# Weight-quadrant sums of the first up-projection group: separate result tiles, earlier loads, and reordered sum steps around the end of the output projection

A Trainium2 kernel in Tile, reviewed for correctness before it was run.

## The reference

~~~python
import math
import jax, jax.numpy as jnp
from jax import lax
import numpy as np
D_MODEL = 2048
BATCH = 1
SEQ = 512
DEPTH = 1
DEC_BATCH = 8
DEC_SEQ = 1
PAST_LEN = 4096
PAGE_SIZE = 128
HEAD_DIM = 64
D_MIX = D_MODEL
D_ATTN = D_MIX // 2
D_CONV = D_MIX - D_ATTN
N_HEADS = D_ATTN // HEAD_DIM
CONV_GROUPS = D_CONV // HEAD_DIM
CONV_WIDTH = 3
D_FF = 4 * D_MODEL
DILATED_CONFIGS = ((128, 1), (512, 4), (2048, 16))
ATTN_WINDOW = max(w for w, _ in DILATED_CONFIGS)
N_BUCKETS = 32
MAX_DISTANCE = 2048
Q_BLOCK = 128
EPS = 1e-6
ATTN_SCALE = HEAD_DIM ** -0.5
D_IN = 3 * D_ATTN + 3 * D_CONV
kernel_name = "hymba_dilated_swa_shortconv_decoder_step"
def _rmsnorm(x, g):
    xf = x.astype(jnp.float32)
    y = xf * lax.rsqrt(jnp.mean(xf * xf, axis=-1, keepdims=True) + EPS)
    return (y * g.astype(jnp.float32)).astype(x.dtype)
def _t5_bucket(dist):
    n_exact = N_BUCKETS // 2
    large = n_exact + (np.log(np.maximum(dist, 1) / n_exact) / np.log(MAX_DISTANCE / n_exact)
                       * (N_BUCKETS - n_exact)).astype(np.int32)
    large = np.minimum(large, N_BUCKETS - 1)
    return np.where(dist < n_exact, dist, large).astype(np.int32)
def _branch_biases(rel_bias):
    return [rel_bias[_t5_bucket(np.arange(w // d + 1) * d)] for w, d in DILATED_CONFIGS]
def _dilated_branch_prompt(q, k, v, bias_k, dil):
    b, s, h, e = q.shape
    nw = bias_k.shape[0] - 1
    L = s // dil
    bq = math.gcd(L, Q_BLOCK)
    nblk = L // bq
    pad = ((0, 0), (nw, 0), (0, 0), (0, 0), (0, 0))
    qb = q.reshape(b, nblk, bq, dil, h, e)
    kp = jnp.pad(k.reshape(b, L, dil, h, e), pad)
    vp = jnp.pad(v.reshape(b, L, dil, h, e), pad)
    idx = np.arange(nblk)[:, None] * bq + np.arange(bq + nw)[None, :]
    kb = kp[:, idx]
    vb = vp[:, idx]
    logits = jnp.einsum('bnqrhe,bnkrhe->bnrhqk', qb, kb).astype(jnp.float32) * ATTN_SCALE
    rel = np.arange(bq)[:, None] - np.arange(bq + nw)[None, :] + nw
    valid = ((rel >= 0) & (rel <= nw))[None] & ((idx - nw) >= 0)[:, None, :]
    bias = bias_k[np.clip(rel, 0, nw)].transpose(2, 0, 1).astype(jnp.float32)
    logits = jnp.where(valid[None, :, None, None], logits + bias[None, None, None], -jnp.inf)
    m = jnp.max(logits, axis=-1)
    p = jnp.exp(logits - m[..., None])
    den = jnp.sum(p, axis=-1)
    o = jnp.einsum('bnrhqk,bnkrhe->bnqrhe', p, vb.astype(jnp.float32)).reshape(b, s, h, e)
    m = m.transpose(0, 1, 4, 2, 3).reshape(b, s, h)
    den = den.transpose(0, 1, 4, 2, 3).reshape(b, s, h)
    return o, m, den
def _dilated_branch_sample(q, kcat, vcat, bias_k, dil):
    b, t, h, e = q.shape
    wb = kcat.shape[1] - t
    nk = bias_k.shape[0]
    j = wb + np.arange(t)[:, None] - np.arange(nk)[None, :] * dil
    valid = j >= 0
    jc = np.maximum(j, 0)
    kg = kcat[:, jc]
    vg = vcat[:, jc]
    logits = jnp.einsum('bthe,btkhe->bhtk', q, kg).astype(jnp.float32) * ATTN_SCALE
    logits = logits + bias_k.T.astype(jnp.float32)[None, :, None, :]
    logits = jnp.where(valid[None, None], logits, -jnp.inf)
    m = jnp.max(logits, axis=-1)
    p = jnp.exp(logits - m[..., None])
    den = jnp.sum(p, axis=-1)
    o = jnp.einsum('bhtk,btkhe->bthe', p, vg.astype(jnp.float32))
    return o, m.transpose(0, 2, 1), den.transpose(0, 2, 1)
def _combine_branches(branches):
    ms = jnp.stack([br[1] for br in branches], axis=0)
    mmax = jnp.max(ms, axis=0)
    num = 0.0
    den = 0.0
    for o_c, m_c, d_c in branches:
        w = jnp.exp(m_c - mmax)
        num = num + w[..., None] * o_c
        den = den + w * d_c
    return num / den[..., None]
def _mixer_inputs(x, g_norm, w_in, q_g, k_g):
    b, s, _ = x.shape
    h = _rmsnorm(x, g_norm)
    proj = jnp.einsum('bsd,dc->bsc', h, w_in)
    cuts = [D_ATTN, 2 * D_ATTN, 3 * D_ATTN, 3 * D_ATTN + D_CONV, 3 * D_ATTN + 2 * D_CONV]
    q, k, v, vc, gate_b, gate_c = jnp.split(proj, cuts, axis=-1)
    q = _rmsnorm(q.reshape(b, s, N_HEADS, HEAD_DIM), q_g)
    k = _rmsnorm(k.reshape(b, s, N_HEADS, HEAD_DIM), k_g)
    v = v.reshape(b, s, N_HEADS, HEAD_DIM)
    u = gate_c * vc
    return q, k, v, u, gate_b
def _depthwise_conv(ucat, w, t):
    y = w[0] * ucat[:, 0:t]
    for i in range(1, CONV_WIDTH):
        y = y + w[i] * ucat[:, i:i + t]
    return y
def _mixer_output(o_attn, y_conv, gate_b, attn_g, conv_g, w_out):
    b, s = o_attn.shape[:2]
    oa = _rmsnorm(o_attn.reshape(b, s, D_ATTN).astype(y_conv.dtype), attn_g)
    oc = _rmsnorm(gate_b * y_conv, conv_g)
    return jnp.einsum('bsc,cd->bsd', jnp.concatenate([oa, oc], axis=-1), w_out)
def _mlp(x, g, w_up, w_down):
    h = _rmsnorm(x, g)
    a = jnp.square(jax.nn.relu(jnp.einsum('bsd,df->bsf', h, w_up)))
    return jnp.einsum('bsf,fd->bsd', a, w_down)
def setup_inputs(seed: int = 0) -> dict:
    key = jax.random.key(seed)
    ks = jax.random.split(key, 17)
    wb = min(ATTN_WINDOW, PAST_LEN)
    f32 = jnp.float32
    def nrm(k, shape, scale=1.0):
        return jax.random.normal(k, shape, f32) * scale
    return {
        "x_prompt": nrm(ks[0], (BATCH, SEQ, D_MODEL)),
        "x_sample": nrm(ks[1], (DEC_BATCH, DEC_SEQ, D_MODEL)),
        "state_attn_k": nrm(ks[2], (DEPTH, DEC_BATCH, wb, N_HEADS, HEAD_DIM)),
        "state_attn_v": nrm(ks[3], (DEPTH, DEC_BATCH, wb, N_HEADS, HEAD_DIM)),
        "state_conv": nrm(ks[4], (DEPTH, DEC_BATCH, CONV_WIDTH - 1, D_CONV)),
        "rel_bias": nrm(ks[5], (N_BUCKETS, N_HEADS), 0.5),
        "norm_mix": 1.0 + nrm(ks[6], (DEPTH, D_MODEL), 0.05),
        "w_in": nrm(ks[7], (DEPTH, D_MODEL, D_IN), D_MODEL ** -0.5),
        "q_norm": 1.0 + nrm(ks[8], (DEPTH, HEAD_DIM), 0.05),
        "k_norm": 1.0 + nrm(ks[9], (DEPTH, HEAD_DIM), 0.05),
        "conv_w": nrm(ks[10], (DEPTH, CONV_WIDTH, D_CONV), CONV_WIDTH ** -0.5),
        "attn_out_norm": 1.0 + nrm(ks[11], (DEPTH, D_ATTN), 0.05),
        "conv_out_norm": 1.0 + nrm(ks[12], (DEPTH, D_CONV), 0.05),
        "w_out": nrm(ks[13], (DEPTH, D_MIX, D_MODEL), D_MIX ** -0.5),
        "norm_mlp": 1.0 + nrm(ks[14], (DEPTH, D_MODEL), 0.05),
        "w_up": nrm(ks[15], (DEPTH, D_MODEL, D_FF), D_MODEL ** -0.5),
        "w_down": nrm(ks[16], (DEPTH, D_FF, D_MODEL), 0.8 * D_FF ** -0.5),
    }
def reference(x_prompt, x_sample, state_attn_k, state_attn_v, state_conv, rel_bias,
              norm_mix, w_in, q_norm, k_norm, conv_w, attn_out_norm, conv_out_norm,
              w_out, norm_mlp, w_up, w_down):
    biases = _branch_biases(rel_bias)
    s_p = x_prompt.shape[1]
    t_s = x_sample.shape[1]
    pw = min(ATTN_WINDOW, s_p)
    wb = state_attn_k.shape[2]
    xp, xs = x_prompt, x_sample
    kp_new, vp_new, cp_new, ks_new, vs_new, cs_new = [], [], [], [], [], []
    for l in range(DEPTH):
        q, k, v, u, gb = _mixer_inputs(xp, norm_mix[l], w_in[l], q_norm[l], k_norm[l])
        o = _combine_branches([_dilated_branch_prompt(q, k, v, bias_c, d)
                               for bias_c, (_, d) in zip(biases, DILATED_CONFIGS)])
        ucat = jnp.pad(u, ((0, 0), (CONV_WIDTH - 1, 0), (0, 0)))
        yc = _depthwise_conv(ucat, conv_w[l], s_p)
        xp = xp + _mixer_output(o, yc, gb, attn_out_norm[l], conv_out_norm[l], w_out[l])
        xp = xp + _mlp(xp, norm_mlp[l], w_up[l], w_down[l])
        kp_new.append(k[:, s_p - pw:])
        vp_new.append(v[:, s_p - pw:])
        cp_new.append(u[:, s_p - (CONV_WIDTH - 1):])
        q, k, v, u, gb = _mixer_inputs(xs, norm_mix[l], w_in[l], q_norm[l], k_norm[l])
        kcat = jnp.concatenate([state_attn_k[l].astype(k.dtype), k], axis=1)
        vcat = jnp.concatenate([state_attn_v[l].astype(v.dtype), v], axis=1)
        o = _combine_branches([_dilated_branch_sample(q, kcat, vcat, bias_c, d)
                               for bias_c, (_, d) in zip(biases, DILATED_CONFIGS)])
        ucat = jnp.concatenate([state_conv[l].astype(u.dtype), u], axis=1)
        yc = _depthwise_conv(ucat, conv_w[l], t_s)
        xs = xs + _mixer_output(o, yc, gb, attn_out_norm[l], conv_out_norm[l], w_out[l])
        xs = xs + _mlp(xs, norm_mlp[l], w_up[l], w_down[l])
        ks_new.append(kcat[:, t_s:t_s + wb])
        vs_new.append(vcat[:, t_s:t_s + wb])
        cs_new.append(ucat[:, t_s:])
    return (xp, xs, jnp.stack(kp_new), jnp.stack(vp_new), jnp.stack(cp_new),
            jnp.stack(ks_new), jnp.stack(vs_new), jnp.stack(cs_new))
_drawn_inputs = setup_inputs
def setup_inputs(seed=0):
    import zlib
    import numpy as np
    out = dict(_drawn_inputs(seed))
    spreads = {}
    factors = {}
    for name, (base, spread) in spreads.items():
        noise = np.random.default_rng([zlib.crc32(name.encode()), seed]).standard_normal(out[name].shape)
        drawn = base * np.exp(spread * noise) if base else spread * noise
        out[name] = __import__('jax').numpy.asarray(drawn.astype(out[name].dtype))
    for name, factor in factors.items():
        out[name] = (out[name] * factor).astype(out[name].dtype)
    return out
~~~

## The kernel before

This version passed the check below.

Parts that the change does not touch are left out, as marked.

~~~python
import math
from collections import deque
from functools import partial
from itertools import chain
from contextlib import ExitStack
import numpy as np
import concourse.bass as bass
import concourse.tile as tile
from concourse import mybir
from concourse._compat import with_exitstack
import concourse._compat as _compat
def _warn_once_fixed(msg, *args, **kwargs):
    kwargs.pop("level", None)
    pass
_compat.warn_once_per_call_stack = _warn_once_fixed
_compat.log.warn_once_per_call_stack = _warn_once_fixed
try:
    import concourse.bass as _b
    _b.log.warn_once_per_call_stack = _warn_once_fixed
except Exception:
    pass
F32 = mybir.dt.float32
F32R = mybir.dt.float32r
AF = mybir.ActivationFunctionType
OP = mybir.AluOpType
AX = mybir.AxisListType
D = 2048
SEQ = 512
NB = 8
TOK = SEQ + NB
HT = TOK // 2
H = 16
E = 64
DA = H * E
FF = 8192
WB = 2048
KT = D // 128
EPS = 1e-6
NEG = -1e30
N_BUCKETS = 32
CONFIGS = ((128, 1), (512, 4), (2048, 16))
LN_EXP_SET = 6
# ... lines 43 to 45 left out
GROUPS = ((1920, 1, 128), (1536, 4, 96), (0, 16, 96))
NP = (128, 97, 96)
GOFF = (0, 128, 225)
NKEY = 321
def _buckets(dist):
# ... lines 51 to 54 left out
    large = np.minimum(large, N_BUCKETS - 1)
    return np.where(dist < n_exact, dist, large).astype(np.int32)
def _count(d):
    return sum(1 for w, s in CONFIGS if d >= 0 and d <= w and d % s == 0)
def _dist_constants(dists):
    oh = np.zeros((N_BUCKETS, len(dists)), np.float32)
    lc = np.full((len(dists),), NEG, np.float32)
    bk = _buckets(np.maximum(dists, 0))
    for i, d in enumerate(dists):
        n = _count(d)
        if n:
            oh[bk[i], i] = 1.0
            lc[i] = math.log(n)
    return oh, lc
@with_exitstack
def hymba_kernel(ctx, tc, xT, wi, wo, wu, wd, state_k, state_v, sconv, relb, relrep, ohp, lcp, ohd, lcd,
                 gains, qkg, convw, yT, okT, ovT, ocp, oks, ovs, ocs):
    nc = tc.nc
    V, S, P, T, SP = nc.vector, nc.scalar, nc.gpsimd, nc.tensor, nc.sync
    cst = ctx.enter_context(tc.tile_pool(name="cst", bufs=1))
    sl = ctx.enter_context(tc.tile_pool(name="sl", bufs=3))
    wk = ctx.enter_context(tc.tile_pool(name="wk", bufs=1))
    dr = ctx.enter_context(tc.tile_pool(name="dr", bufs=1, space=bass.MemoryType.DRAM))
    p1 = ctx.enter_context(tc.tile_pool(name="p1", bufs=2, space=bass.MemoryType.PSUM))
    p2_scope = ExitStack()
    p2 = p2_scope.enter_context(tc.tile_pool(name="p2", bufs=2, space=bass.MemoryType.PSUM))
# ... lines 81 to 83 left out
    def wt(shape=(128, 2, HT), name="w"):
        return wk.tile(list(shape), F32, name=name, tag="w", bufs=16)
    def gt(shape, name="g"):
        return wk.tile(list(shape), F32, name=name, tag="g", bufs=4)
    def flat(t):
        return t.rearrange("p a b -> p (a b)")
    R0 = cst.tile([128, 2, 8, 2, HT], F32R, name="R0")
    R1 = cst.tile([128, 2, 8, 2, HT], F32R, name="R1")
    R2 = cst.tile([128, 2, 8, 2, HT], F32R, name="R2", tag="R2")
    R3 = cst.tile([128, 8, 2, HT], F32, name="R3", tag="R3")
# ... lines 94 to 100 left out
    NS = len(stream)
    raws, his, los = {}, {}, {}
    pos = [0]
    LA = 2
    CL = (WB - 1) * DA // 16
    CC = CL // 23
# ... lines 107 to 114 left out
    def load(i):
        if i < NS and i not in raws:
            raws[i] = sl.tile([128, 8, 128], F32, name="raw", bufs=3)
            SP.dma_start(raws[i], stream[i])
    def split_part(i, h):
        S.activation(his[i][:, h], raws[i][:, h], AF.Copy)
        V.tensor_tensor(los[i][:, h], raws[i][:, h], his[i][:, h].bitcast(F32), OP.subtract)
    def split(i):
        if i < NS and i not in his:
            load(i)
            his[i] = sl.tile([128, 8, 128], F32R, name="whi")
            los[i] = sl.tile([128, 8, 128], F32R, name="wlo")
            split_part(i, slice(0, 8))
            del raws[i]
    def next_half():
# ... lines 130 to 134 left out
        if i >= 12 and not 46 <= i < 96:
            copy_chunk()
            if i % 5 == 0:
                copy_chunk()
        return his.pop(i), los.pop(i)
    bg, bgn = deque(), deque()
    done = {"scores": 0}
    def advance(q):
        while q:
            try:
                next(q[0])
                return
            except StopIteration:
                q.popleft()
# ... lines 149 to 163 left out
    def mm():
        return p1.tile([128, 2, 512], F32, name="mm", bufs=2)
    def wtile():
        return p2.tile([128, 512], F32, name="pw", bufs=2)
    def stile():
        return p2.tile([128, 512], F32, name="pS", bufs=2)
# ... lines 170 to 178 left out
    g_all = cst.tile([128, 3, KT], F32, name="g_all")
# ... lines 180 to 184 left out
    relt = cst.tile([32, H], F32, name="relt")
# ... lines 186 to 191 left out
    for i in range(2):
        raws[i] = sl.tile([128, 8, 128], F32, name="raw", bufs=3)
# ... lines 194 to 202 left out
    qkgt = cst.tile([128, 2], F32, name="qkgt")
    cwt = cst.tile([128, 3, 8], F32, name="cwt")
    sct = cst.tile([128, 8, 2, NB], F32, name="sct")
    ident = cst.tile([128, 128], F32, name="ident")
# ... lines 207 to 209 left out
    bd = cst.tile([128, 128], F32R, name="bd")
# ... lines 211 to 213 left out
    ones_d = cst.tile([128, 128], F32, name="ones_d")
# ... lines 215 to 218 left out
    ones_a = cst.tile([128, 128], F32, name="ones_a")
    V.memset(ones_a, 1.0 / DA)
    sel = cst.tile([128, 64], F32, name="sel")
    V.memset(sel, 0.0)
    V.memset(sel[:, 31:32], 1.0)
    epst = cst.tile([128, 1], F32, name="epst")
# ... lines 225 to 231 left out
    def rstd_gen(out, accs, ones, lead=0):
        yield from wait(lead)
        for t in range(2):
# ... lines 235 to 237 left out
            tmp = wk.tile([128, HT], F32, name="h", bufs=4)
            rsqrt(out[:, t, :], st[:, :HT], tmp)
            yield
    def split_act(hi, lo, src, g):
        S.activation(hi, src, AF.Copy, scale=g)
        V.scalar_tensor_tensor(lo, src, g, hi.bitcast(F32), op0=OP.mult, op1=OP.subtract)
    def xg(k):
        r = R0 if k < 8 else R1
        return r[:, 0, k % 8], r[:, 1, k % 8]
    accs = [wt(name="acc") for _ in range(2)]
    ps0 = [mm(), mm()]
    def x_tile(k):
        if k + 8 < KT:
            load_x(k + 8)
        x = xt.pop(k)
        hi, lo = xg(k)
        split_act(hi, lo, x, g_all[:, 0, k:k + 1])
        acc = accs[k % 2]
        sq = acc if k < 2 else wt(name="sq")
# ... lines 257 to 261 left out
    scr_rr = dr.tile([H, 640], F32, name="scr_rr")
    scr_T = dr.tile([128, 8, 2, 512], F32, name="scr_T")
    scr_qkv = dr.tile([NB, 3, DA], F32, name="scr_qkv")
# ... lines 265 to 280 left out
    for i in range(2):
        his[i] = sl.tile([128, 8, 128], F32R, name="whi")
        los[i] = sl.tile([128, 8, 128], F32R, name="wlo")
# ... lines 284 to 288 left out
    for k in range(KT):
        if k + 2 < KT:
            x_tile(k + 2)
        if k == 0:
# ... lines 293 to 295 left out
            load(3)
        elif k == 3:
            split(2)
            load(4)
            for t_, src in ((qkgt, qkg), (cwt, convw), (sct, sconv)):
                SP.dma_start(t_, src)
        elif k == 5:
            split_part(3, slice(0, 8))
            del raws[3]
            load(5)
            load(6)
        elif k in (7, 8):
            bias_rows(k - 7)
        elif k == 9:
            split(4)
            load(7)
        elif k == 11:
            SP.dma_start(scr_rr, rr)
        elif k == 12:
            split(5)
            toeplitz(0)
            toeplitz(1)
        hi, lo = xg(k)
        for i in range(2):
            wi_ = i + (2 if k >= 8 else 0)
            block(ps0[i], his[wi_], los[wi_], k % 8, hi, lo, k == 0, k == KT - 1, bgs=False)
    for _ in rstd_gen(rstd, accs, ones_d):
        pass
# ... lines 324 to 331 left out
    def late(j, tb):
        if tb < 2 and j < 7:
            return flat(R3[:, 7])[:, 128 * tb:128 * tb + 256]
        if tb == 2 and j < 6:
            return flat(R3[:, 6])
        return wt((128, 512), name="lg")
    RAW, TB = {}, {}
    def norm_gen(j, raw, sq, gain, hi, lo, k_out):
        for t in range(2):
# ... lines 341 to 344 left out
            r0 = wk.tile([128, HT], F32, name="h", bufs=4)
            S.activation(r0, st[:, :HT], AF.Ln, bias=epst)
            S.activation(r0, r0, AF.Exp, scale=-0.5)
            t1 = wk.tile([128, HT], F32, name="h", bufs=4)
# ... lines 349 to 352 left out
            yield from wait(3)
        S.activation(hi, flat(raw), AF.Copy)
        V.tensor_tensor(lo, flat(raw), hi.bitcast(F32), OP.subtract)
        if k_out is not None:
            SP.dma_start(k_out, flat(raw)[:, :SEQ])
        done["norm", j] = done.get(("norm", j), 0) + 1
    def attn_gen(j):
# ... lines 360 to 376 left out
        S.activation(vv[:, :, :, 0], sv, AF.Copy)
        V.tensor_tensor(vv[:, :, :, 1], sv, vv[:, :, :, 0].bitcast(F32), OP.subtract)
        yield
        pt = {}
        def products(tbs):
            ss = [stile() for _ in range(2)]
            out, c = {}, 0
            for tb in tbs:
# ... lines 385 to 392 left out
                c += w
            return out
        def score(hp, tb, s):
            w = (tb + 1) * 128
            lg = late(j, tb) if hp else wt((128, 512), name="lg")
            sm = wk.tile([128, 4], F32, name="sm", bufs=8)
# ... lines 399 to 408 left out
        def trans(hp, tb):
            lg, sm = pt.pop((hp, tb))
            st = stile() if (hp, tb) in ((0, 3), (1, 0)) else wtile()
            for s in range(tb + 1):
# ... lines 413 to 415 left out
            S.activation(pth[:, :tb + 1, q], sv, AF.Copy)
            V.tensor_tensor(ptl[:, :tb + 1, q], sv, pth[:, :tb + 1, q].bitcast(F32), OP.subtract)
        def pv(hp):
            st = stile()
# ... lines 420 to 453 left out
    def ev_qkv(t, j, ps):
# ... lines 455 to 463 left out
        if t < 2:
            sh, sl_ = (wk.tile([128, 2, HT], F32R, name="sq", tag=g_, bufs=n_) for g_, n_ in (("w", 16), ("g", 4)))
            S.activation(sh, raw, AF.Square)
            sq = wt(name="tmp")
            P.tensor_tensor(sq, raw, raw, OP.mult)
            P.tensor_tensor(sl_, sq, sh.bitcast(F32), OP.subtract)
            hi, lo = (qh, ql) if t == 0 else (kh, kl)
            bgn.append([24 if j else 30, j, norm_gen(j, raw, (sh, sl_), qkgt[:, t:t + 1], hi, lo, okT[:, j] if t else None)])
        else:
            SP.dma_start(ovT[:, j], flat(raw)[:, :SEQ])
            bg.append(attn_gen(j))
    def proj(ev, ps=None):
        ps = ps or mm()
        for h in range(2):
            wh, wl = next_half()
            for k in range(8):
                hi, lo = xg(8 * h + k)
                block(ps, wh, wl, k, hi, lo, h == 0 and k == 0, h == 1 and k == 7)
        ev(ps)
    ev_qkv(0, 0, ps0[0])
# ... lines 484 to 488 left out
    def dec_gen():
# ... lines 490 to 520 left out
        for n in range(len(items) + 1):
# ... lines 522 to 528 left out
            if n:
                b, g = items[n - 1]
                t = tiles.pop(("k", b, g))
                V.tensor_reduce(sc[:NP[g], g, b * H:(b + 1) * H], t[:NP[g]], axis=AX.X, op=OP.add)
            pre(n + 2)
# ... lines 534 to 549 left out
        sm = wk.tile([128, 4], F32, name="sm", bufs=8)
# ... lines 551 to 563 left out
        pT = wt((128, 3, 128), name="pT")
        yield from wait(2)
        for g in range(3):
            S.activation(pT[:NP[g], g, :], st[:NP[g], g * 128:(g + 1) * 128], AF.Copy)
        loaded = set()
        def prev(n):
            if n < len(items) and n not in loaded:
                loaded.add(n)
                load_kv(state_v, new_v, "v", *items[n])
        od = wtile()
        prev(0)
        prev(1)
        yield from wait(12)
        for n in range(len(items) + 1):
            if n < len(items):
                b, g = items[n]
                t = tiles["v", b, g]
                w = pT[:NP[g], g, b * H:(b + 1) * H]
                V.tensor_tensor(t[:NP[g]], t[:NP[g]], w[:, :, None].to_broadcast([NP[g], H, E]), OP.mult)
            yield from wait(6)
            if n and items[n - 1][1]:
                b, g = items[n - 1]
                a = tiles["v", b, 0]
                V.tensor_tensor(a[:NP[g]], a[:NP[g]], tiles.pop(("v", b, g))[:NP[g]], OP.add)
                if g == 2:
                    a = tiles.pop(("v", b, 0)).rearrange("p h e -> p (h e)")
                    yield from wait(10 if b < NB - 1 else 14)
                    for c in range(4):
                        T.matmul(od[32 * c:32 * c + 32, :256], sel[:, 31 - b:63 - b], a[:, 256 * c:256 * c + 256],
                                 start=b == 0, stop=b == NB - 1, skip_group_check=True)
                    prev(n + 2)
            prev(n + 2)
            yield from wait(3)
        os = wt((128, 256), name="os")
        S.activation(os, od[:, :256], AF.Copy)
        yield from wait(4)
        st = wtile()
        for f in range(2):
            T.transpose(st[:, f * 128:(f + 1) * 128], os[:, f * 128:(f + 1) * 128], ident)
        yield from wait(2)
        for f in range(2):
            S.activation(R3.rearrange("p (c f) a b -> p f c (a b)", f=2)[:, f, :, SEQ:],
                         st[:, f * 128:(f + 1) * 128].rearrange("p (c b) -> p c b", c=4)[:, :, :NB], AF.Copy)
    cp_o = cst.tile([128, 8, 2], F32, name="cp_o")
    cs_o = cst.tile([128, 8, 2, NB], F32, name="cs_o")
    CV = {}
    def ev_conv(t, j, ps):
        if t == 0:
            CV["v"] = wt(name="vc")
            V.tensor_tensor(CV["v"], ps[:, :, :HT], rstd, OP.mult)
        elif t == 1:
            gc = wt(name="gc")
            V.tensor_tensor(gc, ps[:, :, :HT], rstd, OP.mult)
            up = wt((128, TOK + 2), name="up")
            P.memset(up[:, 0:2], 0.0)
            V.tensor_tensor(up[:, 2:], flat(gc), flat(CV.pop("v")), OP.mult)
            y = wt(name="y")
            yf = flat(y)
            V.tensor_scalar(yf, up[:, 2:], cwt[:, 2, j:j + 1], None, op0=OP.mult)
            for i in (1, 0):
                V.scalar_tensor_tensor(yf[:, :SEQ], up[:, i:i + SEQ], cwt[:, i, j:j + 1], yf[:, :SEQ],
                                       op0=OP.mult, op1=OP.add)
                V.scalar_tensor_tensor(yf[:, SEQ:], sct[:, j, i, :], cwt[:, i, j:j + 1], yf[:, SEQ:],
                                       op0=OP.mult, op1=OP.add)
            P.tensor_copy(cp_o[:, j, :], up[:, SEQ:SEQ + 2])
            P.tensor_copy(cs_o[:, j, 0, :], sct[:, j, 1, :])
            P.tensor_copy(cs_o[:, j, 1, :], up[:, SEQ + 2:])
            CV["y"] = y
        else:
            c = wt(name="c")
            V.tensor_tensor(c, ps[:, :, :HT], rstd, OP.mult)
            V.tensor_tensor(c, c, CV.pop("y"), OP.mult)
            split_act(R2[:, 0, j], R2[:, 1, j], c, g_all[:, 1, 8 + j:9 + j])
            if j == 0:
                CV["acc"] = wt(name="acc_c")
                S.activation(CV["acc"], c, AF.Square)
            else:
                sq = wt(name="sq")
                S.activation(sq, c, AF.Square)
                V.tensor_tensor(CV["acc"], CV["acc"], sq, OP.add)
    bg.append(dec_gen())
    for j in range(8):
        for t in range(3):
            proj(lambda ps: ev_conv(t, j, ps))
    drain()
    S.dma_start(ocp, cp_o)
    S.dma_start(ocs, cs_o)
    X1 = {k: (gt([128, 2, 2, HT], name="x1") if k % 2 == 0 else None) for k in range(8)}
    def x1(k):
        return X1[k - k % 2][:, k % 2] if k < 8 else R3[:, k - 8]
    rstd_c = wt(name="rstd_c")
    rstd_a = wt(name="rstd_a")
    def o_gen():
        acc = wt(name="acc_a")
        for k in range(8):
            sq = wt(name="sq") if k else acc
            S.activation(sq, R3[:, k], AF.Square)
            if k:
                V.tensor_tensor(acc, acc, sq, OP.add)
            yield from wait(4)
        yield from rstd_gen(rstd_a, [acc], ones_a, 8)
        for k in range(8):
            V.tensor_tensor(R3[:, k], R3[:, k], rstd_a, OP.mult)
            split_act(R0[:, 0, k], R0[:, 1, k], R3[:, k], g_all[:, 1, k:k + 1])
            yield from wait(14)
    bg.append(rstd_gen(rstd_c, [CV["acc"]], ones_a, 11))
    bg.append(o_gen())
    for o in range(16):
        xr = wt(name="xr")
        SP.dma_start(xr, xT[:, o])
        ps = mm()
        wh, wl = next_half()
        for k in range(8):
            block(ps, wh, wl, k, R2[:, 0, k], R2[:, 1, k], k == 0, k == 7)
        tmp = wt(name="tmp")
        V.tensor_tensor(tmp, ps[:, :, :HT], rstd_c, OP.mult)
        if o == 15:
            drain()
        V.tensor_tensor(x1(o), tmp, xr, OP.add)
    OPS = ("B11", "T1", "T2", "B21", "T3", "B22", "T4")
    scr_x1 = dr.tile([128, KT, 2, HT], F32, name="scr_x1")
    scr_a = dr.tile([128, 8, 7, 4, HT], F32, name="scr_a")
    def slot(flat_ap, n, kts):
        size = 2 * kts * HT
        v = flat_ap[:, n * size:(n + 1) * size].rearrange("p (h k n) -> p h k n", h=2, k=kts)
        return v[:, 0], v[:, 1]
    def split2(hi, lo, src, eng=V):
        S.activation(hi, src, AF.Copy)
        eng.tensor_tensor(lo, src, hi.bitcast(F32), OP.subtract)
    XO = {"B11": slot(R1f, 0, 8), "T1": slot(R1f, 1, 8), "T2": slot(R2f, 0, 8), "B21": slot(R2f, 1, 8),
          "T3": slot(R0f, 0, 8), "B22": slot(R0f, 1, 8)}
    groups = []
    for i in range(32):
        groups.append(("up", i, 0, {(o, h): wu[2 * i + o, h] for o in range(2) for h in range(2)}))
    for c in range(8):
        for g in range(4):
            groups.append(("down", c, g, {(o, h): wd[c, g, o, h].rearrange("p r k n -> p (r k) n")
                                          for o in range(2) for h in range(2)}))
    NG = len(groups)
    Q = {}
    ADDED = (0, 1, 2, 3, 31, 32, 33)
    def q_load(gi, o, h):
        if gi >= NG:
            return
        src = groups[gi][3][o, h]
        if o == 0:
            t = sl.tile([128, 8, 128], F32, name="raw", bufs=3)
            Q[gi, o, h] = t
            SP.dma_start(t, src)
        elif gi < 2:
            Q[gi, o, h] = [wt((128, 4, 128), name="rw") for _ in range(2)]
            for i in range(2):
                SP.dma_start(Q[gi, o, h][i], src[:, 4 * i:4 * i + 4])
        else:
            t = gt([128, 8, 128], name="rg")
            Q[gi, o, h] = t
            SP.dma_start(t, src)
        if (o, h) == (1, 0) and gi in ADDED:
            a22 = groups[gi][3][1, 1]
            if gi < 2:
                for i in range(2):
                    P.dma_start(Q[gi, o, h][i], a22[:, 4 * i:4 * i + 4], accum_op=OP.add)
            else:
                P.dma_start(t, a22, accum_op=OP.add)
    def pieces(*qs):
        if any(isinstance(q, list) for q in qs):
            for i in range(2):
                yield tuple(q[i] if isinstance(q, list) else q[:, 4 * i:4 * i + 4] for q in qs)
        else:
            yield qs
    def q_sum(gi, i):
        out, a, b, op = SUMS[i]
        if gi < NG and not (i == 1 and gi in ADDED):
            for o_, a_, b_ in pieces(Q[gi, *out], Q[gi, *a], Q[gi, *b]):
                V.tensor_tensor(o_, a_, b_, op)
    SUMS = {1: ((1, 0), (1, 0), (1, 1), OP.add),
            2: ((0, 0), (1, 0), (0, 0), OP.subtract),
            3: ((1, 0), (1, 1), (0, 0), OP.subtract),
            4: ((0, 0), (0, 1), (0, 0), OP.subtract)}
    AQ = ((0, 0), (1, 0), (0, 0), (0, 1), (1, 0), (0, 0), (1, 1))
    WHL = {}
    def q_split_gen(n, halves=False):
        gi, pi = divmod(n, 7)
        if gi >= NG:
            return
        hi = sl.tile([128, 8, 128], F32R, name="whi")
        lo = sl.tile([128, 8, 128], F32R, name="wlo")
        WHL[n] = hi, lo
        ops = list(pieces(hi, lo, Q[gi, *AQ[pi]]))
        if halves:
            for h_, l_, q_ in ops:
                S.activation(h_, q_, AF.Copy)
            yield
            for h_, l_, q_ in ops:
                V.tensor_tensor(l_, q_, h_.bitcast(F32), OP.subtract)
        else:
            for o_ in ops:
                split2(*o_)
            yield
    def q_split(n):
        next(q_split_gen(n), None)
    def q_prep(n):
        gi, pi = divmod(n, 7)
        if pi == 0:
            for o, h in ((1, 0), (1, 1), (0, 0)):
                q_load(gi + 1, o, h)
        if pi == 4:
            q_load(gi + 1, 0, 1)
        if n:
            q_split(n + 2)
        if pi == 3:
            q_sum(gi + 1, 1)
        elif pi == 5:
            q_sum(gi + 1, 2)
        elif pi == 0:
            q_sum(gi, 3)
        elif pi == 1:
            q_sum(gi, 4)
    acc2 = wt(name="acc2")
    def pair_a(i):
        xa = x1(i)
        V.tensor_tensor(xa[:, 1], xa[:, 1], xa[:, 0], OP.subtract)
        yield
        split2(XO["B11"][0][:, i], XO["B11"][1][:, i], xa[:, 0])
        yield
        split2(XO["T1"][0][:, i], XO["T1"][1][:, i], xa[:, 1])
        yield
    def pair_b(i):
        xa, xb = x1(i), x1(i + 8)
        V.tensor_tensor(xa[:, 1], xb[:, 1], xa[:, 1], OP.subtract)
        yield
        split2(XO["T2"][0][:, i], XO["T2"][1][:, i], xa[:, 1])
        yield
        split2(XO["B21"][0][:, i], XO["B21"][1][:, i], xb[:, 0])
        V.tensor_tensor(xa[:, 0], xa[:, 1], xa[:, 0], OP.subtract)
        V.tensor_tensor(xa[:, 1], xb[:, 0], xa[:, 1], OP.subtract)
        yield
    def square_gen(n, x1t):
        sq = wt(name="sq") if n else acc2
        S.activation(sq, x1t, AF.Square)
        if n:
            V.tensor_tensor(acc2, acc2, sq, OP.add)
        yield
    def out_done(n, o, ps):
        late = q_split_gen(2, True) if n == 15 else iter(())
        next(late, None)
        x1t = wt(name="x1t")
        V.tensor_tensor(x1t, ps[:, :, :HT], x1(o), OP.add)
        SP.dma_start(scr_x1[:, o], x1t)
        S.activation(x1(o), x1t, AF.Copy, scale=g_all[:, 2, o:o + 1])
        next(late, None)
        bg.append(chain(wait(2), pair_b(o - 8) if n % 2 else pair_a(o)))
        if n >= 14:
            drain()
        if n == 15:
            bg.append(late_gen())
            bg.append(chain(wait(24), square_gen(n, x1t)))
        else:
            next(square_gen(n, x1t), None)
    for n, o in enumerate(out_order):
        ps = mm()
        wh, wl = next_half()
        if n == 11:
            for q in ((1, 0), (1, 1), (0, 0)):
                q_load(0, *q)
        elif n == 13:
            q_sum(0, 1)
            q_load(0, 0, 1)
        elif n == 14:
            q_split(0)
            q_sum(0, 2)
        elif n == 15:
            q_split(1)
        for k in range(8):
            block(ps, wh, wl, k, R0[:, 0, k], R0[:, 1, k], k == 0, k == 7)
        if n < 15:
            out_done(n, o, ps)
    last_ps = ps
    p2_scope.close()
    p3 = ctx.enter_context(tc.tile_pool(name="p3", bufs=2, space=bass.MemoryType.PSUM))
    def late_gen():
        xs = [X1[2 * i] for i in range(4)]
        for i in range(4):
            split2(XO["T3"][0][:, 2 * i:2 * i + 2], XO["T3"][1][:, 2 * i:2 * i + 2], xs[i][:, :, 0])
            yield from wait(5)
        for i in range(2):
            split2(XO["B22"][0][:, 4 * i:4 * i + 4], XO["B22"][1][:, 4 * i:4 * i + 4], R3[:, 4 * i:4 * i + 4, 1])
            yield from wait(10)
        t4 = cst.tile([128, 2, 8, HT], F32R, name="T4x", tag="R3")
        XO["T4"] = t4[:, 0], t4[:, 1]
        for i in range(4):
            split2(t4[:, 0, 2 * i:2 * i + 2], t4[:, 1, 2 * i:2 * i + 2], xs[i][:, :, 1])
            yield from wait(5)
    DO, free_slots = {}, deque()
    dslots = [slot(r, n, 4) for r in (R1f, R0f) for n in range(4)]
    RA = {}
    KEPT = ("B11", "B21", "T3", "B22")
    def a_load(c, names=OPS):
        RA.setdefault(c, {})
        if c and "B11" in names:
            t = cst.tile([128, 4, 4, HT], F32, name="ra", tag="R3")
            RA[c].update({name: [(0, 4, t[:, i])] for i, name in enumerate(KEPT)})
        for name in names:
            if name not in RA[c]:
                RA[c][name] = [(k, k + 2, wt((128, 2, HT), name="ra")) for k in (0, 2)]
            for k0, k1, v in RA[c][name]:
                SP.dma_start(v, scr_a[:, c, OPS.index(name), k0:k1])
    def put(c, name, src):
        s_ = free_slots.popleft()
        DO[c, name] = s_
        for k0, k1, v in src:
            if isinstance(s_, list):
                for i in range(2):
                    v_ = v if k1 - k0 == 2 else v[:, 2 * i:2 * i + 2]
                    if k0 <= 2 * i < k1:
                        split2(s_[0][i], s_[1][i], v_)
            else:
                split2(s_[0][:, k0:k1], s_[1][:, k0:k1], v)
    def op_gen(c):
        for i, name in enumerate(OPS):
            put(c, name, RA[c].pop(name))
            if c == 0:
                a_load(c, OPS[i + 3:i + 4])
            yield
    def op_view(s_):
        if isinstance(s_, list):
            return tuple((lambda kt, h=h: s_[h][kt // 2][:, kt % 2, :]) for h in range(2))
        return tuple((lambda kt, h=h: s_[h][:, kt, :]) for h in range(2))
    def product(n, ps, x, kts):
        wh, wl = WHL.pop(n)
        for k in range(8):
            r, kt = divmod(k, kts)
            for m, (a, b) in enumerate(((wh, x[0]), (wh, x[1]), (wl, x[0]))):
                T.matmul(ps[:, r, :HT], a[:, k, :], b(kt),
                         start=n % 7 in ((0, 1, 3) if kts == 8 else (0, 1)) and kt == 0 and m == 0,
                         stop=kt == kts - 1 and m == 2, skip_group_check=True)
                if m:
                    step()
    FIRST = 3
    rstd2 = wt(name="rstd2")
    relu, todo, A12 = deque(), deque(), {}
    def out_a(k, names, src):
        i = [OPS.index(name) for name in names]
        SP.dma_start(scr_a[:, k // 8, i[0]:i[-1] + 1:max(1, i[-1] - i[0]), k % 4], src)
    def square_out(t, k, n, late=False):
        if late:
            V.scalar_tensor_tensor(t, t, 0.0, rstd2, op0=OP.max, op1=OP.mult)
            relu.append(partial(square_out, t, k, n))
            return
        S.activation(t, t, AF.Square)
        if k % 8 < 4:
            A12[k] = t
            out_a(k, ("B11",), t[:, 0:1])
            todo.append((n + 7, partial(sum_t1, t, k)))
        else:
            out_a(k, ("B21", "B22"), t)
            if k >= 60:
                n += 14
            a = A12.pop(k - 4)
            t2 = wt(name="t2")
            todo.append((n + 1, partial(sum_t2, t2, a, t)))
            todo.append((n + 1, partial(sum_t3, a, t, k)))
            todo.append((n + 1, partial(sum_t4, t2, t, k)))
    def sum_t1(a, k):
        V.tensor_tensor(a[:, 0], a[:, 1], a[:, 0], OP.subtract)
        out_a(k, ("T1",), a[:, 0:1])
    def sum_t2(t2, a, b):
        V.tensor_tensor(t2[:, 0], b[:, 1], a[:, 0], OP.subtract)
    def sum_t3(a, b, k):
        V.tensor_tensor(a[:, 1], b[:, 1], a[:, 1], OP.subtract)
        out_a(k, ("T3",), a[:, 1:2])
    def sum_t4(t2, b, k):
        V.tensor_tensor(t2[:, 1], b[:, 0], t2[:, 0], OP.subtract)
        out_a(k, ("T2", "T4"), t2)
    acc = None
    gens = {}
    y_last = yT[:, KT - 4:].rearrange("p (r o) t n -> p r o t n", o=2)
    ACCT = (3, 10, 17, 24)
    LOADS = ((0, 3), (0, 6), (1, 2), (1, 5), (2, 1), (2, 4), (3, 0))
    for n in range(7 * NG):
        gi, pi = divmod(n, 7)
        kind, c, g, _ = groups[gi]
        if pi == 0:
            pa, pb = (p1, p3) if gi % 2 == 0 else (p3, p1)
            nm = {p1: "mm", p3: "mn"}
            A_ = pa.tile([128, 2, 512], F32, name=nm[pa], bufs=2)
            if kind == "up":
                cs = [wt(name="cs") for _ in range(2)]
        elif pi == 1:
            D_ = pb.tile([128, 2, 512], F32, name=nm[pb], bufs=2)
        elif pi == 3 and kind == "up":
            C_ = pa.tile([128, 2, 512], F32, name=nm[pa], bufs=2)
        ps = {0: A_, 1: None if pi < 1 else D_, 3: None if pi < 3 else C_}[{0: 0, 1: 1, 2: 0, 3: 3, 4: 0, 5: 1, 6: 0}[pi]]
        q_prep(n)
        if not 30 <= gi <= 32 and (n % 3 != 2 or 4 <= gi <= 10):
            copy_chunk()
        product(n, ps, op_view(XO[OPS[pi]] if kind == "up" else DO[c, OPS[pi]]), 8 if kind == "up" else 4)
        if kind == "up":
            v = ps[:, 0, :HT]
            if pi == 0:
                S.activation(cs[0][:, 0], v, AF.Copy)
                if gi == 0:
                    out_done(15, 15, last_ps)
            elif pi == 1:
                S.activation(cs[1][:, 1], v, AF.Copy)
            elif pi == 2:
                S.activation(cs[0][:, 1], v, AF.Copy)
            elif pi == 3:
                V.tensor_tensor(cs[0][:, 0], v, cs[0][:, 0], OP.add)
            elif pi == 4:
                V.tensor_tensor(cs[1][:, 1], v, cs[1][:, 1], OP.add)
            elif pi == 5:
                V.tensor_tensor(cs[0][:, 1], v, cs[0][:, 1], OP.add)
            else:
                S.activation(cs[1][:, 0], v, AF.Copy)
            if relu:
                relu.popleft()()
            if pi >= 5:
                t = cs[pi - 5]
                k = 2 * c + pi - 5
                if gi < FIRST:
                    todo.append((7 * FIRST - 2, partial(square_out, t, k, 7 * FIRST, True)))
                else:
                    V.scalar_tensor_tensor(t, t, 0.0, rstd2, op0=OP.max, op1=OP.mult)
                    relu.append(partial(square_out, t, k, n))
            if gi == 2 and pi == 4:
                st = p3.tile([128, 2, 512], F32, name="mn", bufs=2)
                for t in range(2):
                    T.matmul(st[:, t, :HT], ones_d, acc2[:, t, :], start=True, stop=True)
                for t in range(2):
                    rsqrt(rstd2[:, t], st[:, t, :HT], wk.tile([128, HT], F32, name="h", bufs=4))
        else:
            av = acc[:, 4 * g:4 * g + 4].rearrange("p (r o) t n -> p r o t n", o=2)
            o, t = ((0, 0), (1, 1), (0, 1), (0, 0), (1, 1), (0, 1), (1, 0))[pi]
            dst, v = av[:, :, o, t, :], ps[:, :, :HT]
            if pi == 0:
                C_ = pa.tile([128, 2, 512], F32, name=nm[pa], bufs=2)
                S.activation(C_[:, :, :HT], v, AF.Copy)
            if pi == 0:
                if relu:
                    relu.popleft()()
            else:
                for r in range(2) if n == 7 * NG - 1 else [slice(0, 2)]:
                    V.tensor_tensor(dst[:, r], v[:, r], dst[:, r], OP.add)
# ... lines 1008 to 1012 left out
        if n == 31 * 7 + 3:
            acc = cst.tile([128, KT, 2, HT], F32, name="yacc", tag="R2")
# ... lines 1015 to 1020 left out
        if kind == "up" and gi == 31:
            if pi < 2:
                free_slots.extend(dslots[2 * pi:2 * pi + 2])
            elif pi in (4, 5):
                free_slots.extend(dslots[2 * pi - 4:2 * pi - 2])
            if pi == 0:
# ... lines 1027 to 1029 left out
        elif kind == "down":
            if g == 3:
                free_slots.append(DO.pop((c, OPS[pi])))
            if gi == 32 and pi in (0, 2, 3):
                next(gens[0])
            if c == 0 and (g, pi) in ((0, 0), (1, 0)):
                free_slots.append([[wk.tile([128, 2, HT], F32R, name="wo", tag="w", bufs=16)
# ... lines 1037 to 1050 left out
def kernel(x_prompt, x_sample, state_attn_k, state_attn_v, state_conv, rel_bias,
# ... lines 1052 to 1057 left out
    A = lambda a: np.asarray(a)
    C = np.ascontiguousarray
    def cols(v):
        return A(v).reshape(-1, 128).T
    oh_p, lc_p = _dist_constants([511 - i for i in range(640)])
    oh_d, lc_d = _dist_constants(G0 + G1 + G2)
    x = np.concatenate([A(x_prompt).reshape(SEQ, D), A(x_sample).reshape(NB, D)], 0)
    rel = A(rel_bias)
    ins = {
# ... lines 1067 to 1075 left out
        "relrep": np.tile(rel, (1, NB)),
        "ohp": oh_p,
        "lcp": np.tile(lc_p, (H, 1)),
        "ohd": oh_d,
        "lcd": np.tile(lc_d, (128, 1)),
        "gains": np.stack([cols(norm_mix), np.concatenate([cols(attn_out_norm), cols(conv_out_norm)], 1),
                           cols(norm_mlp)], 1),
        "qkg": np.stack([np.tile(A(q_norm).reshape(E), 2), np.tile(A(k_norm).reshape(E), 2)], 1),
# ... lines 1084 to 1096 left out
    for name, a in ins.items():
        a = C(a)
        arrays[name] = a
        args.append(nc.dram_tensor(name, a.shape, _mybir.dt.from_np(a.dtype), kind="ExternalInput").ap())
    for name, shape in outs.items():
        args.append(nc.dram_tensor(name, shape, _mybir.dt.float32, kind="ExternalOutput").ap())
# ... lines 1103 to 1106 left out
    tok = lambda a: C(a.transpose(2, 1, 0).reshape(1, 1, SEQ, H, E))
    return (C(y[:SEQ]).reshape(1, SEQ, D), C(y[SEQ:]).reshape(NB, 1, D), tok(r["okT"]), tok(r["ovT"]),
            C(r["ocp"].transpose(2, 1, 0)).reshape(1, 1, 2, DA),
            r["oks"].reshape(1, NB, WB, H, E), r["ovs"].reshape(1, NB, WB, H, E),
            C(r["ocs"].transpose(3, 2, 1, 0)).reshape(1, NB, 2, DA))
~~~

## The change

The seven-product scheme needs, besides A21+A22, three derived weight operands for its first up-projection group: A21+A22−A11, A22 minus that, and A12 minus that. The change computes all three during the last output-projection tiles instead of forming the last two in place at the start of the MLP, so the first products do not wait for a chain of VectorE sums. Two of the sums go into fresh tiles of the shared working tag, and their splits take them from there. The third is still written over A11's tile, once A11 has been split. The loads of the lower quadrants start one output tile earlier to feed this.

~~~diff
--- before.py
+++ after.py
@@ -730,9 +730,23 @@
             for i in range(2):
                 yield tuple(q[i] if isinstance(q, list) else q[:, 4 * i:4 * i + 4] for q in qs)
         else:
             yield qs
+    FS = {}
+    def first_sums(i):
+        if i == 2:
+            t, a, b = [wt((128, 4, 128), name="rs") for _ in range(2)], Q[0, 1, 0], Q[0, 0, 0]
+        else:
+            t, a, b = [wt((128, 4, 128), name="rs") for _ in range(2)], Q[0, 1, 1], FS[2]
+        FS[i] = t
+        for o_, a_, b_ in pieces(t, a, b):
+            V.tensor_tensor(o_, a_, b_, OP.subtract)
     def q_sum(gi, i):
+        if gi == 0:
+            if i == 4:
+                for o_, a_, b_ in pieces(Q[0, 0, 0], Q[0, 0, 1], FS[2]):
+                    V.tensor_tensor(o_, a_, b_, OP.subtract)
+            return
         out, a, b, op = SUMS[i]
         if gi < NG and not (i == 1 and gi in ADDED):
             for o_, a_, b_ in pieces(Q[gi, *out], Q[gi, *a], Q[gi, *b]):
                 V.tensor_tensor(o_, a_, b_, op)
@@ -748,9 +762,9 @@
             return
         hi = sl.tile([128, 8, 128], F32R, name="whi")
         lo = sl.tile([128, 8, 128], F32R, name="wlo")
         WHL[n] = hi, lo
-        ops = list(pieces(hi, lo, Q[gi, *AQ[pi]]))
+        ops = list(pieces(hi, lo, FS.pop(n) if n in FS else Q[gi, *AQ[pi]]))
         if halves:
             for h_, l_, q_ in ops:
                 S.activation(h_, q_, AF.Copy)
             yield
@@ -776,9 +790,9 @@
         elif pi == 5:
             q_sum(gi + 1, 2)
         elif pi == 0:
             q_sum(gi, 3)
-        elif pi == 1:
+        elif pi == 1 and gi:
             q_sum(gi, 4)
     acc2 = wt(name="acc2")
     def pair_a(i):
         xa = x1(i)
@@ -822,19 +836,22 @@
             next(square_gen(n, x1t), None)
     for n, o in enumerate(out_order):
         ps = mm()
         wh, wl = next_half()
-        if n == 11:
-            for q in ((1, 0), (1, 1), (0, 0)):
+        if n == 10:
+            for q in ((1, 0), (1, 1)):
                 q_load(0, *q)
+        elif n == 11:
+            q_load(0, 0, 0)
         elif n == 13:
-            q_sum(0, 1)
             q_load(0, 0, 1)
+            first_sums(2)
+            first_sums(4)
         elif n == 14:
             q_split(0)
-            q_sum(0, 2)
         elif n == 15:
             q_split(1)
+            q_sum(0, 4)
         for k in range(8):
             block(ps, wh, wl, k, R0[:, 0, k], R0[:, 1, k], k == 0, k == 7)
         if n < 15:
             out_done(n, o, ps)
~~~

## The check

The check is the build for the chip, then a run in the instruction-level simulator with its race detector on. The run must end, and the outputs must be finite and agree with the reference within bounds. The ways it can end:

A. it passes
B. a data race: two accesses to the same memory (SBUF, PSUM or DRAM) that nothing orders, a PSUM bank conflict among them
C. a semaphore race: a wait that different increments can meet, or an increment or clear that is not ordered with a wait and can change what the wait sees
D. deadlock or hang: instructions wait on each other for ever, whether the build finds the cycle, the simulator stops, or the run times out
E. NaN or inf turns up in an output or on the way
F. wrong values: finite, but they differ from the reference by more than the check allows
G. a read of memory that was never written or still holds another tile's data, or an access out of bounds
H. the build refuses the kernel: no space, an operand or instruction that the hardware rules do not allow, or a check of the builder such as low-precision accumulation
I. the chip stops the program with an error

## The review, before the run

**Operand algebra, group 0.** In the old code, `q_sum(0, 2)` overwrote `Q[0,0,0]` with S2 = (A21+A22)−A11. `q_sum(0, 3)` overwrote `Q[0,1,0]` with A22−S2, and `q_sum(0, 4)` overwrote `Q[0,0,0]` with A12−S2. Going through `AQ` with the new code:
- Product 0 reads `Q[0,0,0]` = A11. It is split at n=14, before anything overwrites it.
- Product 1 reads `Q[0,1,0]` = A21+A22, formed by the accumulating DMA because 0 is in `ADDED`. Nothing overwrites it now.
- Product 2 takes `FS.pop(2)` = S2.
- Product 3 reads `Q[0,0,1]` = A12.
- Product 4 takes `FS.pop(4)` = A22−S2.
- Product 5 reads `Q[0,0,0]` = A12−S2, written at n=15.
- Product 6 reads `Q[0,1,1]` = A22.

The operand order of each subtraction is the old one, so the values match bit for bit.

**Trace order of the FS dictionary.** `FS[2]` is read by `first_sums(4)` at n=13 and by `q_sum(0, 4)` at n=15. It is popped only when `q_split_gen(2, True)` first advances in `out_done(15, 15, last_ps)`, after product 0 of the MLP. Key 4 is popped in `q_prep(2)`. Keys are global product numbers, so no later group meets 2 or 4.

**Leftover calls.** `q_prep(0)` still calls `q_sum(0, 3)`, which now returns at once. `elif pi == 1 and gi` keeps S4 from being formed twice. Later groups keep their old path.

**Write-after-read on A11's tile.** `q_sum(0, 4)` writes `Q[0,0,0]` after `first_sums(2)` and `q_split(0)` have read it in traced order. Tile orders these accesses. The loads, the accumulating DMA and the first sums are also tracked accesses to pool tiles.

**Slots of tag "w" (16): the place that deserves the least trust.** Four `rs` tiles are added, and four `rw` tiles are loaded one output tile earlier.
- At n=13 the long-lived tiles are `acc2` 1, `rw` 4 and `rs` 4, which is 9. That leaves 7 for `x1t` and `sq`, two per output tile, and neither needs a later tile to be released.
- At `q_prep(0)` the four `rw` tiles of group 1 bring it to 13. `Q[0,1,0]` now has its last reader in `q_split(1)`, so two slots come back there: 11.
- `cs[0]` makes 12 and `x1t` of tile 15 makes 13. Product 2's split then releases two, leaving 11. `cs[1]` makes 12.
- The late `sq` of tile 15 comes after more releases (`FS[4]` at `q_prep(2)`).

No live tile's last reader depends on the allocation that would wait for it, so there is no slot cycle. From group 1 on, the count is the old one.

**Slots of "raw", "whi" and "wlo" (3 each).** `Q[0,0,0]` is still loaded at n=11 and `Q[0,0,1]` at n=13, so the raw order is unchanged. Their last reads, in `q_prep(3)` and `q_prep(1)`, precede the fourth raw load in `q_prep(4)`. The splits still come in the order 0, 1, 2, 3.

**Shapes.** An `rs` tile is 4·128 = 512 floats, below the tag's 522. `pieces` pairs lists with `[:, 4 * i:4 * i + 4]` slices of the whole tiles, so each operand is [128, 4, 128]. Both halves of `whi` and `wlo` are written, and nothing unwritten is read.

**Other points found safe.** All SBUF inputs start at partition 0. PSUM tiles, matmul start flags and DRAM traffic are untouched, apart from the earlier load of the lower quadrants. Tile generates all semaphores here.

Chances: A 92%, B 1%, C 1%, D 3%, E 0.5%, F 1%, G 0.5%, H 0.5%, I 0.5%.

Forecast: A

## The result

The version passed the check. It also gave the right result on a Trainium2 chip.

## An earlier try

An earlier version of this change deadlocked:

~~~text
DeadlockException: Deadlock detected!
Tile rg_9923 (needed by I-9924, InstTensorTensor from kernel.py::742) is waiting for a slot of tag 'g' of pool 'wk' (bufs=4); all of that tag's slots are held by x1_7948, x1_7949, x1_7950, x1_7951.
If the tiles on a line above must be live at the same time, raise bufs= for their tag or give some of them another tag.
  line 1118, in kernel: with _tile.TileContext(nc) as tc:
~~~

From that version to this one:

~~~diff
--- before.py
+++ after.py
@@ -728,28 +728,29 @@
     def pieces(*qs):
         if any(isinstance(q, list) for q in qs):
             for i in range(2):
                 yield tuple(q[i] if isinstance(q, list) else q[:, 4 * i:4 * i + 4] for q in qs)
         else:
             yield qs
     FS = {}
     def first_sums(i):
         if i == 2:
-            t, a, b = gt([128, 8, 128], name="rg"), Q[0, 1, 0], Q[0, 0, 0]
+            t, a, b = [wt((128, 4, 128), name="rs") for _ in range(2)], Q[0, 1, 0], Q[0, 0, 0]
         else:
-            t, a, b = gt([128, 8, 128], name="rg"), Q[0, 1, 1], FS[2]
+            t, a, b = [wt((128, 4, 128), name="rs") for _ in range(2)], Q[0, 1, 1], FS[2]
         FS[i] = t
         for o_, a_, b_ in pieces(t, a, b):
             V.tensor_tensor(o_, a_, b_, OP.subtract)
     def q_sum(gi, i):
         if gi == 0:
             if i == 4:
-                V.tensor_tensor(Q[0, 0, 0], Q[0, 0, 1], FS[2], OP.subtract)
+                for o_, a_, b_ in pieces(Q[0, 0, 0], Q[0, 0, 1], FS[2]):
+                    V.tensor_tensor(o_, a_, b_, OP.subtract)
             return
         out, a, b, op = SUMS[i]
         if gi < NG and not (i == 1 and gi in ADDED):
             for o_, a_, b_ in pieces(Q[gi, *out], Q[gi, *a], Q[gi, *b]):
                 V.tensor_tensor(o_, a_, b_, op)
     SUMS = {1: ((1, 0), (1, 0), (1, 1), OP.add),
             2: ((0, 0), (1, 0), (0, 0), OP.subtract),
             3: ((1, 0), (1, 1), (0, 0), OP.subtract),
             4: ((0, 0), (0, 1), (0, 0), OP.subtract)}
@@ -831,23 +832,24 @@
         if n == 15:
             bg.append(late_gen())
             bg.append(chain(wait(24), square_gen(n, x1t)))
         else:
             next(square_gen(n, x1t), None)
     for n, o in enumerate(out_order):
         ps = mm()
         wh, wl = next_half()
         if n == 10:
-            for q in ((1, 0), (1, 1), (0, 0)):
+            for q in ((1, 0), (1, 1)):
                 q_load(0, *q)
-        elif n == 12:
+        elif n == 11:
+            q_load(0, 0, 0)
+        elif n == 13:
             q_load(0, 0, 1)
-        elif n == 13:
             first_sums(2)
             first_sums(4)
         elif n == 14:
             q_split(0)
         elif n == 15:
             q_split(1)
             q_sum(0, 4)
         for k in range(8):
             block(ps, wh, wl, k, R0[:, 0, k], R0[:, 1, k], k == 0, k == 7)
~~~

## Which parts matter

Each of these was run through the same check:

- the change without its part at lines 752 to 752 (from `ops = list(pieces(hi, lo, Q[gi, *AQ[pi]]))`) of the kernel before: gave wrong values ("output 0 (1, 512, 2048): relative error 1.137e+00 (under 2e-2 is asked for); farthest at (0, 402, 597): -14.28335189819336 for 0.9413388967514038 / output 1 (8, 1, 2048): relative error 1.536e+00 (under 2e-2 is asked for); farthest at (7, 0, 742): -14.734068870544434 for -2.254220485687256 / output 2 (1, 1, 512, 16, 64): relative error 4.519e-07 (under 2e-2 is asked for); farthest at (0, 0, 96, 9, 4): 1.2262300252914429 for 1.2262334823608398")

## Why

**The split source decides the values, and a run shows it.** Product 2 of group 0 needs S2 = (A21+A22)−A11, and product 4 needs A22−S2. Both now live in the `rs` tiles, not in `Q`. The line `ops = list(pieces(hi, lo, FS.pop(n) if n in FS else Q[gi, *AQ[pi]]))` fetches them.

With that line put back as it was, the check reported a relative error of 1.137e+00 on output 0 and 1.536e+00 on output 1. Output 2 stayed at 4.519e-07. The code explains the pattern. Product 2 would split `Q[0,0,0]`, which `q_sum(0, 4)` had already overwritten with A12−S2 at n=15. Product 4 would split `Q[0,1,0]`, still A21+A22. Only the MLP result depends on these operands. Output 2 is the prompt key cache, written long before.

**The tag of the sum tiles is what the deadlock message points at.** The earlier try took the sums from `gt`, tag 'g', with four slots. Those were held by the four `x1` tiles, one per even k in `X1`. In code order:
- the `x1` tiles are first written in the preceding projection loop;
- the waiting write is in `first_sums`, at n=13 of the second loop;
- the last reads of the `x1` tiles come later, in `late_gen`, which is queued by `out_done(15, 15, last_ps)` after product 0 of the MLP and reads `xs[i][:, :, 1]`.

So `rg_9923` waited for slots whose last readers stand behind it in the code, and the build reported the deadlock. The message names waiter and holders. It does not print the rest of the cycle, that is, what kept those later readers from being scheduled first.

The passing version uses `[wt((128, 4, 128), name="rs") for _ in range(2)]`, tag "w" with 16 slots. At n=13, `acc2`, four `rw` and four `rs` make 9, besides the short-lived `x1t` and `sq`. Counted in code order, the highest number of live tiles around the handover is 13: `acc2`, two `rw` of group 0, four `rs`, four `rw` of group 1, `cs[0]` and the last `x1t`. No write there needs a slot whose release lies ahead of it in the code.

**A11's tile is reused only after its readers.** `first_sums(2)` reads it at n=13 and `q_split(0)` at n=14. `q_sum(0, 4)` writes it at n=15. Tile orders these accesses as traced. Had the write been traced before `q_split(0)`, product 0 would have used A12−S2: ordered, finite and wrong (not run).

**The guard on the second call.** `elif pi == 1 and gi:` skips `q_sum(0, 4)` in `q_prep(1)`. By then `FS[2]` has been popped in `out_done(15, 15, last_ps)`. Without the guard, the lookup of `FS[2]` would fail while the kernel is traced (not run).

**Operand forms.** An `rs` value is a list of two [128, 4, 128] tiles. `pieces` cuts whole tiles to match, so the rewritten `q_sum(0, 4)` loops over `pieces(Q[0, 0, 0], Q[0, 0, 1], FS[2])`. The subtraction orders are those of the old `SUMS`.

**Not settled.** Between the two versions the loads of `Q[0,0,0]` and `Q[0,0,1]` also moved, from n=10 and n=12 to n=11 and n=13. No run separates that from the change of tag, so whether the earlier load times would build is open. No run shows whether the change saves time.

## On a chip

The version also gave the right result on a Trainium2 chip; nothing is shown of runs with other timings. `Q[0,1,0]` is filled by a load followed by an accumulating DMA on the same bytes, and the Trainium skill ("DMA: Bandwidth & Descriptors") says such a pair is ordered only by waiting for the first one's semaphore. That the wait is there rests on Tile's dependency tracking and on the two passes, since no semaphore appears in the kernel.

## The review in hindsight

The forecast was right. Two steps decided it. The first followed all seven products through `AQ` and named the source of each: "Product 2 takes `FS.pop(2)` = S2" and "Product 4 takes `FS.pop(4)` = A22−S2". The run with the old split line confirms that these two lookups carry the result.

The second step was the slot count for tag "w", marked as the place of least trust and worked to a peak of 13 against 16. The earlier deadlock was of this kind, on another tag, so the suspicion was aimed at the right mechanism.

The count is taken in code order. Tiles such as the previous `x1t` and `sq` or the `rw` tiles of `Q[0,1,0]` can still hold slots, so 13 of 16 does not show that no write waits. The sentence the count ended with, "No live tile's last reader depends on the allocation that would wait for it", is therefore still needed.

## What to carry to other kernels

When a sum moves out of place into a new tile, list for every consumer which tile it reads now. A consumer left on the old tile can give finite wrong values, as the run with the old split line did. Before choosing the new tile's tag, find the last reader of every tile already holding that tag's slots: if those readers stand later in the code than the new tile's first write and all slots are taken, suspect a deadlock at the build. Prefer a tag with room at that point of the code, counted tile by tile; the count follows code order while the scheduler may reorder, so check the last readers there too and let the build confirm it.
